# A change to a kernel

A Trainium2 kernel in raw Bass. Each change is traced through the code before it is run; then its result is given, and at the end why.

## The inputs

From the reference program:

~~~python
D_MODEL = 1024
BATCH = 1
SEQ = 256
DEPTH = 2
N_MIXERS = 2
N_ATTN_LAYERS = (DEPTH + 1) // 2
N_SSM_LAYERS = DEPTH // 2
HEAD_DIM = 64
N_HEADS = D_MODEL // (2 * HEAD_DIM)
Q_BLOCK = 128
REL_BUCKETS = 32
REL_MAX_DIST = 128
GROUP_CH = 16
GROUPS = D_MODEL // GROUP_CH
SSM_STATE = 64
SSM_CHUNK = 128
D_FF = 2816
FFN_RESIDUAL = 0.5
PLE_DIM = 256
N_NORMS = 8
RMS_EPS = 1e-6
NEG_INF = -1e30
DEPTH_2 = 1
N_Q_HEADS = 8
N_KV_HEADS = 2
WINDOW = 128
ATT_BLOCK = 128
N_BUCKETS = 32
MAX_DISTANCE = 128
REC_HEADS = 4
REC_KEY_DIM = 128
REC_VAL_DIM = 128
REC_CHUNK = 64
EPS = 1e-6
ATT_Q_W = N_Q_HEADS * HEAD_DIM
ATT_KV_W = N_KV_HEADS * HEAD_DIM
REC_K_W = REC_HEADS * REC_KEY_DIM
REC_V_W = REC_HEADS * REC_VAL_DIM
IN_W = ATT_Q_W + 2 * ATT_KV_W + 2 * REC_K_W + 2 * REC_V_W + 2 * D_MODEL
_drawn_inputs = setup_inputs
def setup_inputs(seed=0):
    out = dict(first_inputs(seed))
    for name, value in second_inputs(seed + 1).items():
        if name != "x":
            out[name + "_2"] = value
    return out
def setup_inputs(seed=0):
    import zlib
    import numpy as np
    out = dict(_drawn_inputs(seed))
    spreads = {}
    factors = {'ssm_lam_re': 64.0,
     'ssm_b_re': 2.856,
     'ssm_b_im': 2.865,
     'ssm_c_re': 2.846,
     'ssm_c_im': 2.875,
     'ssm_b_glu': 8.0,
     'rel_bias_2': 3.139,
     'norm_ffn1_2': 6.564,
     'norm_mix_2': 4.636,
     'attn_sinks_2': 64.0,
     'rec_norm_2': 34.198,
     'norm_ffn2_2': 6.859,
     'norm_ple_2': 64.0,
     'w_ple_gate_2': 2.921}
    for name, (base, spread) in spreads.items():
        noise = np.random.default_rng([zlib.crc32(name.encode()), seed]).standard_normal(out[name].shape)
        drawn = base * np.exp(spread * noise) if base else spread * noise
        out[name] = __import__('jax').numpy.asarray(drawn.astype(out[name].dtype))
    for name, factor in factors.items():
        out[name] = (out[name] * factor).astype(out[name].dtype)
    return out
~~~

## The kernel

This version passes the check below. Parts that the changes do not touch are left out, as marked.

~~~python
import math
from contextlib import ExitStack
import numpy as np
import concourse.bass as bass
from concourse import mybir
D = 1024
S = 256
FF = 2816
NF = FF // 128
U = 2048
HU = U // 2
NRAW = 4
NSPLIT = 4
AHEAD = 3
T = 2
NC = S // T
NG = 23
NROW = 2
MAGIC = 12582912.0
TWO_PI = 6.2831850051879883
class I:
    @staticmethod
    def tensor_tensor(*a, **k):
        return lambda e: e.tensor_tensor(*a, **k)
    @staticmethod
    def tensor_scalar(*a, **k):
        return lambda e: e.tensor_scalar(*a, **k)
    @staticmethod
    def scalar_tensor_tensor(*a, **k):
        return lambda e: e.scalar_tensor_tensor(*a, **k)
    @staticmethod
    def tensor_copy(*a, **k):
        return lambda e: e.tensor_copy(*a, **k)
    @staticmethod
    def tensor_reduce(*a, **k):
        return lambda e: e.tensor_reduce(*a, **k)
    @staticmethod
    def tensor_tensor_scan(*a, **k):
        return lambda e: e.tensor_tensor_scan(*a, **k)
    @staticmethod
    def reciprocal(*a, **k):
        return lambda e: e.reciprocal(*a, **k)
    @staticmethod
    def memset(*a, **k):
        return lambda e: e.memset(*a, **k)
    @staticmethod
    def activation(*a, **k):
        return lambda e: e.activation(*a, **k)
    @staticmethod
    def matmul(*a, **k):
        return lambda e: e.matmul(*a, **k)
    @staticmethod
    def transpose(*a, **k):
        return lambda e: e.transpose(*a, **k)
class Queue:
    def __init__(self, sem):
        self.sem, self.count, self.ops, self.seen = sem, 0, [], {}
    def wait(self, *toks):
        for sem, value in toks:
            if self.seen.get(id(sem), 0) < value:
                self.seen[id(sem)] = value
                self.ops.append(lambda e, s=sem, v=value: e.wait_ge(s, v))
    def do(self, op, *toks):
        self.wait(*toks)
        self.count += 1
        self.ops.append(lambda e: op(e).then_inc(self.sem, 1))
        return (self.sem, self.count)
    def link(self, op, *toks):
        return self.do(op, *toks, (self.sem, self.count))
    def quiet(self, op):
        self.ops.append(op)
    def run(self, e):
        for op in self.ops:
            op(e)
def program(nc, w, rows, cols, pT, b1c, ssm_s, ssm_b, ssm_c, oh, iot, idn, eo, x, out, scr):
    f32, f32r, i32 = mybir.dt.float32, mybir.dt.float32r, mybir.dt.int32
    ALU, ACT, AX = mybir.AluOpType, mybir.ActivationFunctionType, mybir.AxisListType
    MUL, ADD, SUB, MAX = ALU.mult, ALU.add, ALU.subtract, ALU.max
    ctx = ExitStack()
    with ctx:
        def sb(name, shape, dt=f32):
            return ctx.enter_context(nc.sbuf_tensor(name, shape, dt))
        def sem(name):
            return ctx.enter_context(nc.semaphore(name))
# ... lines 85 to 87 left out
        X = sb("X", [128, 2, D])
        xn = sb("xn", [128, 2, D])
        xhi = sb("xhi", [128, 8, S], f32r)
        xlo = sb("xlo", [128, 8, S], f32r)
        hhi = sb("hhi", [128, 4, S], f32r)
        hlo = sb("hlo", [128, 4, S], f32r)
# ... lines 94 to 96 left out
        phi = sb("phi", [128, 2, S], f32r)
        plo = sb("plo", [128, 2, S], f32r)
# ... lines 99 to 102 left out
        SW = 21248
        SC = sb("SC", [128, SW])
        PS = ctx.enter_context(nc.psum_tensor("PS", [128, 8, 512], f32))
        V, A, G, PE, SP = (Queue(sem(n)) for n in ("s_dve", "s_act", "s_pool", "s_pe", "s_sp"))
        s_raw = [sem(f"s_raw{i}") for i in range(NRAW)]
        s_g = [sem(f"s_g{i}") for i in range(NROW)]
        s_out = sem("s_out")
        small = [0]
        def load(dst, src, *toks, q=SP, **kw):
            s = sem(f"s_ld{small[0]}")
            small[0] += 1
            q.wait(*toks)
            q.quiet(lambda e: e.dma_start(dst, src, **kw).then_inc(s, 16))
            return (s, 16)
        n_units = w.shape[0]
        n_half = 2 * n_units
        lo_tok = {}
        pe_done = {}
        loaded = [0]
        split_n = [0]
        def load_unit(u):
            slot = u % NRAW
            if u >= NRAW:
                SP.wait(lo_tok[2 * (u - NRAW) + 1])
            SP.quiet(lambda e: e.dma_start(raw[:, slot, :], w[u]).then_inc(s_raw[slot], 16))
        def split(v):
            u, half, slot = v // 2, v % 2, v % NSPLIT
            src = raw[:, u % NRAW, half * HU:(half + 1) * HU]
            hi, lo = whi[:, slot, :], wlo[:, slot, :]
            there = (s_raw[u % NRAW], 16 * (u // NRAW + 1))
            free = [pe_done[v - NSPLIT]] if v >= NSPLIT else []
            t = A.do(I.activation(hi, src, ACT.Copy), there, *free)
            lo_tok[v] = V.do(I.tensor_tensor(lo, src, hi.bitcast(f32), SUB), t)
            if half and u + NRAW < n_units:
                load_unit(u + NRAW)
        def use(v):
            while split_n[0] <= min(v + AHEAD, n_half - 1):
                split(split_n[0])
                split_n[0] += 1
            PE.wait(lo_tok[v])
            return whi[:, v % NSPLIT, :], wlo[:, v % NSPLIT, :]
        vn = [0]
        def next_half():
            v = vn[0]
            vn[0] += 1
            return (v, *use(v))
        def mm(o, l, r, start, stop):
            PE.quiet(I.matmul(o, l, r, start=start, stop=stop))
        def mm_t(o, l, r, start, stop):
            return PE.do(I.matmul(o, l, r, start=start, stop=stop))
        bf = [[] for _ in range(8)]
        fillers = []
        def fill(n=1):
            for _ in range(n):
                while fillers:
                    try:
                        next(fillers[0])
                        break
                    except StopIteration:
                        fillers.pop(0)
        def drain():
            while fillers:
                fill()
        gn = [0]
        g_free = {}
        g_order = list(range(NG))
        def load_row(i):
            slot = i % NROW
            if i >= NROW:
                SP.wait(g_free[i - NROW])
            SP.quiet(lambda e: e.dma_start(gr[:, slot, :], rows[g_order[i]:g_order[i] + 1, :].to_broadcast([128, D]))
                     .then_inc(s_g[slot], 16))
        def row():
            i = gn[0]
            gn[0] += 1
            return gr[:, i % NROW, :], (s_g[i % NROW], 16 * (i // NROW + 1)), i
        def row_done(i, tok):
            g_free[i] = tok
            if i + NROW < NG:
                load_row(i + NROW)
        stc = [0]
        def stat(n=1):
            stc[0] += n
            assert stc[0] <= 640
            return st[:, stc[0] - n:stc[0]]
        t_id = load(idt[:, :], idn)
        t_x = [load(X[:, h, :], x[0, 128 * h:128 * h + 128, :]) for h in range(2)]
        t_b1 = load(b1t[:, :], b1c)
        t_ct = load(ct[:, :], cols)
        for i in range(NROW):
            load_row(i)
        for u in range(NRAW):
            load_unit(u)
        mh = stat(16)
        t_mh = G.do(I.memset(mh, -0.5))
        def rstd(ss, n, width, tok):
            ms, r = stat(n), stat(n)
            t = G.do(I.tensor_scalar(ms, ss, 1.0 / width, 1e-6, MUL, ADD), *tok)
            t = G.do(I.tensor_tensor(r, ms, mh[:, 0:n], ALU.pow), t, t_mh)
            return r, t
        xt = list(t_x)
        xn_free = [[], []]
        xT_free = []
        xT_tok = []
        def transposed(h, banks, xt_in):
            for kq in range(2):
                b = banks[kq]
                PE.wait(*bf[b], t_id, xt_in)
                for i in range(4):
                    o, a = PS[:, b, 128 * i:128 * i + 128], xn[:, h, 128 * (4 * kq + i):128 * (4 * kq + i) + 128]
                    if i < 3:
                        PE.quiet(I.transpose(o, a, idt[:, :]))
                    else:
                        t = PE.do(I.transpose(o, a, idt[:, :]))
                xn_free[h] = [t]
                p = PS[:, b, :].rearrange("p (k t) -> p k t", k=4)
                hi = xhi[:, 4 * kq:4 * kq + 4, 128 * h:128 * h + 128]
                lo = xlo[:, 4 * kq:4 * kq + 4, 128 * h:128 * h + 128]
                ta = A.do(I.activation(hi, p, ACT.Copy), t, *xT_free)
                tv = V.do(I.tensor_tensor(lo, p, hi.bitcast(f32), SUB), ta)
                bf[b] = [tv]
                xT_tok.append(tv)
        def norm_x():
            g, tg, gi = row()
            xT_tok.clear()
            for h in range(2):
                ss = stat()
                t = A.do(I.activation(xn[:, h, :], X[:, h, :], ACT.Square, accum_out=ss), xt[h], *xn_free[h])
                r, t = rstd(ss, 1, D, [t])
                t = V.do(I.scalar_tensor_tensor(xn[:, h, :], X[:, h, :], r, g, MUL, MUL), t, tg)
                transposed(h, (4 + 2 * h, 5 + 2 * h), t)
            row_done(gi, t)
        def add_normed(y_tok, half_w, y):
            g, tg, gi = row()
            for h in range(2):
                ss = stat()
                src, toks = y(h)
                t = A.do(I.activation(xn[:, h, :], src, ACT.Square, accum_out=ss),
                         *y_tok, *toks, *xn_free[h])
                r, t = rstd(ss, 1, D, [t])
                t = V.do(I.scalar_tensor_tensor(xn[:, h, :], src, r, g, MUL, MUL), t, tg)
                tx = V.do(I.scalar_tensor_tensor(X[:, h, :], xn[:, h, :], half_w, X[:, h, :], MUL, ADD), t, xt[h])
                xt[h] = tx
                xn_free[h] = [tx]
                for b in (2 * h, 2 * h + 1):
                    bf[b] = [t]
            row_done(gi, tx)
        def flat(b):
            return PS[:, b:b + 2, :].rearrange("p a n -> p (a n)")
        def ybank(h):
            return flat(2 * h), []
        def as_half(v, hi, lo, ahi, alo, first, last, base=0, n=D):
            t = None
            for h in range(2):
                l_hi, l_lo = ahi[:, 128 * h:128 * h + 128], alo[:, 128 * h:128 * h + 128]
                for i, (l, r) in enumerate(((l_hi, hi), (l_hi, lo), (l_lo, hi))):
                    for c in range(2):
                        o = PS[:, base + 2 * h + c, :]
                        args = (o, l, r[:, 512 * c:512 * c + 512], first and i == 0, last and i == 2)
                        if h == 1 and i == 2 and c == 1:
                            t = mm_t(*args)
                        else:
                            mm(*args)
            pe_done[v] = t
            return t
        def linear_as(ahi, alo, kts, base=0, toks=()):
            for b in range(base, base + 4):
                PE.wait(*bf[b])
            PE.wait(*toks)
            for k in range(kts):
                v, hi, lo = next_half()
                t = as_half(v, hi, lo, ahi[:, k, :], alo[:, k, :], k == 0, k == kts - 1, base)
                fill()
            return t
        def ws_half(o, k0=0):
            v, hi, lo = next_half()
            hi, lo = (a.rearrange("p (k n) -> p k n", k=8) for a in (hi, lo))
            for k in range(8):
                mm(o, hi[:, k, :], xhi[:, k, :], k == 0, False)
                mm(o, hi[:, k, :], xlo[:, k, :], False, False)
                if k < 7:
                    mm(o, lo[:, k, :], xhi[:, k, :], False, False)
            pe_done[v] = mm_t(o, lo[:, 7, :], xhi[:, 7, :], False, True)
            return pe_done[v]
        h_free = [[] for _ in range(4)]
        sg_free = [[], []]
        hf_free = [[], []]
        def ffn():
            h_tok = {}
            def up(f):
                b = 4 + f % 3
                PE.wait(*bf[b], *xT_tok)
                ws_half(PS[:, b, 0:S])
                t = ws_half(PS[:, b, S:2 * S])
                ts = A.do(I.activation(sg[:, f % 2, :], PS[:, b, 0:S], ACT.Silu), t, *sg_free[f % 2])
                tm = V.do(I.tensor_tensor(hf[:, f % 2, :], PS[:, b, S:2 * S], sg[:, f % 2, :], MUL),
                          ts, *hf_free[f % 2])
                bf[b] = [tm]
                sg_free[f % 2] = [tm]
                th = A.do(I.activation(hhi[:, f % 4, :], hf[:, f % 2, :], ACT.Copy), tm, *h_free[f % 4])
                tl = V.do(I.tensor_tensor(hlo[:, f % 4, :], hf[:, f % 2, :], hhi[:, f % 4, :].bitcast(f32), SUB), th)
                hf_free[f % 2] = [tl]
                h_tok[f] = tl
                fill()
            def down(j):
                for f in (2 * j, 2 * j + 1):
                    v, hi, lo = next_half()
                    if f == 0:
                        for b in range(4):
                            PE.wait(*bf[b])
                    PE.wait(h_tok[f])
                    t = as_half(v, hi, lo, hhi[:, f % 4, :], hlo[:, f % 4, :], f == 0, f == NF - 1)
                    h_free[f % 4] = [t]
                return t
            for j in range(NF // 2):
                up(2 * j)
                up(2 * j + 1)
                if j == NF // 2 - 1:
                    xT_free[:] = [pe_done[vn[0] - 1]]
                if j:
                    down(j - 1)
            return down(NF // 2 - 1)
        def ple(layer, normed):
            prj = SC[:, 0:2 * D].rearrange("p (h n) -> p h n", h=2)
            pr = SC[:, 2 * D:2 * D + 2 * S].rearrange("p (k t) -> p k t", k=2)
            tp = load(pr, pT[layer], *sc_free)
            ta = A.do(I.activation(phi[:, :, :], pr, ACT.Copy), tp, *p_free)
            tv = V.do(I.tensor_tensor(plo[:, :, :], pr, phi[:, :, :].bitcast(f32), SUB), ta)
            t = linear_as(phi, plo, 2, base=4, toks=[tv])
            p_free[:] = [t]
            tc = []
            for h in range(2):
                tc.append(A.do(I.activation(prj[:, h, :], flat(4 + 2 * h), ACT.Copy), t, *sc_free))
                bf[4 + 2 * h] = bf[5 + 2 * h] = [tc[h]]
            norm_x()
            t = linear_as(xhi, xlo, 8, toks=xT_tok)
            xT_free[:] = [t]
            m_tok = []
            for h in range(2):
                ts = A.do(I.activation(xn[:, h, :], flat(2 * h), ACT.Sigmoid), t, *xn_free[h])
                bf[2 * h] = bf[2 * h + 1] = [ts]
                m_tok.append(V.do(I.tensor_tensor(prj[:, h, :], prj[:, h, :], xn[:, h, :], MUL), ts, tc[h]))
                xn_free[h] = [m_tok[h]]
            if normed:
                add_normed([], 1.0, lambda h: (prj[:, h, :], [m_tok[h]]))
            else:
                for h in range(2):
                    xt[h] = V.do(I.tensor_tensor(X[:, h, :], X[:, h, :], prj[:, h, :], ADD), m_tok[h], xt[h])
            sc_free[:] = [xt[0], xt[1]]
        sc_free = []
        p_free = []
        class Cut:
            def __init__(self, at=0):
                self.at = at
            def __call__(self, n):
                self.at += n
                assert self.at <= SW, self.at
                return SC[:, self.at - n:self.at]
        def in128(a):
            return a.rearrange("p (b t) -> p b t", t=128)
        def turned(a):
            return in128(a)[:, :, ::-1]
        def bias_tiles(k, cut, nh, hole):
# ... lines 366 to 370 left out
            t2 = load(ohs[0:32, :], oh, *sc_free)
            PE.wait(*bf[7], t1, t2)
            t = mm_t(PS[0:nh, 7, 0:384], tab[0:32, 0:nh], ohs[0:32, :], True, True)
            t = V.do(I.tensor_copy(vec[0:nh, :], PS[0:nh, 7, 0:384]), t)
# ... lines 375 to 384 left out
        def diff_attention():
# ... lines 386 to 398 left out
            for h in range(8):
                b = 4 + h % 3
                PE.wait(*bf[b], *xT_tok)
                ws_half(PS[:, b, 0:S])
                t = ws_half(PS[:, b, S:2 * S])
                ta = A.do(I.activation(turned(q[:, h, :]), in128(PS[:, b, 0:S]), ACT.Copy, scale=0.125), t, *sc_free)
                tq[h] = A.do(I.activation(kk[:, h, :], PS[:, b, S:2 * S], ACT.Copy), t)
                bf[b] = [tq[h]]
            t = linear_as(xhi, xlo, 8, toks=xT_tok)
            xT_free[:] = [t]
            for h in range(2):
                tvv = A.do(I.activation(vv[:, h, :], flat(2 * h), ACT.Copy), t)
                bf[2 * h] = bf[2 * h + 1] = [tvv]
            pr_free = [[] for _ in range(4)]
            sc_fr = [[] for _ in range(4)]
# ... lines 414 to 418 left out
            for h in range(8):
# ... lines 420 to 446 left out
                pr_free[i0] = pr_free[i1] = [ta[-1]]
                PE.wait(*bf[6], *ta, t_id)
                for c in range(3):
                    o, a = PS[:, 6, 128 * c:128 * c + 128], at[:, h % 2, 128 * c:128 * c + 128]
# ... lines 451 to 453 left out
                bf[6] = [t]
                PE.wait(*bf[7], t, tvv)
                vc = slice(128 * h, 128 * h + 128)
                mm(PS[:, 7, 128:256], aT[:, h % 2, 0:128], vv[:, 0, vc], True, False)
# ... lines 458 to 468 left out
            for c in range(2):
                for h in range(8):
                    vc = slice(128 * h, 128 * h + 128)
                    tn = V.do(I.scalar_tensor_tensor(xn[:, c, vc], o_s[:, c, vc], r[:, 2 * h + c:2 * h + c + 1], g8, MUL, MUL),
                              t, tg8, *xn_free[c])
                transposed(c, (4 + 2 * c, 5 + 2 * c), tn)
            sc_free[:] = [tn, xT_tok[-1], t]
            t = linear_as(xhi, xlo, 8, toks=xT_tok)
            xT_free[:] = [t]
            return t
        ssm = {}
        def small_exp(dst, src, tmp, t):
            kf, r, p = tmp[0:3]
            ki = tmp[3].bitcast(i32)
            t = V.do(I.tensor_scalar(kf, src, 1.4426950408889634, MAGIC, MUL, ADD), t)
            t = V.do(I.tensor_scalar(kf, kf, MAGIC, -126.0, SUB, MAX), t)
            t = V.do(I.tensor_scalar(kf, kf, 127.0, None, ALU.min), t)
            t = V.do(I.scalar_tensor_tensor(r, kf, -0.693145751953125, src, MUL, ADD), t)
            t = V.do(I.scalar_tensor_tensor(r, kf, -1.42860682030941723212e-6, r, MUL, ADD), t)
            c = [1.0 / math.factorial(i) for i in range(9)]
            t = V.do(I.tensor_scalar(p, r, c[8], c[7], MUL, ADD), t)
            for i in range(6, -1, -1):
                t = V.do(I.tensor_tensor(p, p, r, MUL), t)
                t = V.do(I.tensor_scalar(p, p, c[i], None, ADD), t)
            t = V.do(I.tensor_scalar(kf, kf, 127.0, 8388608.0, ADD, MUL), t)
            t = V.do(I.tensor_copy(ki, kf), t)
            return V.do(I.tensor_tensor(dst, p, ki.bitcast(f32), MUL), t)
        def ssm_prep():
# ... lines 497 to 523 left out
            def turns(o, f, t):
                t = ts(o, f, MAGIC, MAGIC, ADD, SUB, t)
                return tt(o, f, o, SUB, t)
# ... lines 527 to 549 left out
            def bc(a):
                return a[:, :, None].to_broadcast([128, 32, 32])
            def cmul(our, oui, xr, xi, zr, zi, toks, last):
                a = tt(our, xr, bc(zr), MUL, *toks)
                b = tt(t1, xi, bc(zi), MUL, *toks, *last)
                a = tt(our, our, t1, SUB, a, b)
                b = tt(oui, xr, bc(zi), MUL, *toks)
                c = tt(t1, xi, bc(zr), MUL, a)
                return [a, tt(oui, oui, t1, ADD, b, c)]
# ... lines 559 to 601 left out
        def s5():
# ... lines 603 to 608 left out
            vr, vi, zr, zi, t1 = (cut(N4) for _ in range(5))
            xr, xi = ([cut(N4) for _ in range(2)] for _ in range(2))
            yy = cut(S)
            pre = ssm["toks"]
            t_io = load(io, iot, *pre)
            tt = lambda o, a, b, op, *k: V.link(I.tensor_tensor(o, a, b, op), *k)
            ts = lambda o, a, s1, s2, o1, o2, *k: V.link(I.tensor_scalar(o, a, s1, s2, o1, o2), *k)
            p4 = lambda a: a.rearrange("p (j n) -> p j n", j=4)
            t_u = []
# ... lines 618 to 638 left out
            for c in range(8):
                i = c % 2
                by = 4 + i
                PE.wait(*bf[0], *bf[1], *bf[2], *bf[3], *bf[by], *t_u, *pre)
                for j in range(4):
                    for k in range(2):
# ... lines 645 to 697 left out
            g1, tg1, gi1 = row()
            g2, tg2, gi2 = row()
            t = linear_as(xhi, xlo, 8, toks=xT_tok)
            z1 = zb[0]
            for h in range(2):
                tz1 = V.link(I.tensor_tensor(z1[:, h, :], flat(2 * h), g1, ADD), t, tg1)
                bf[2 * h] = bf[2 * h + 1] = [tz1]
            row_done(gi1, tz1)
            t = linear_as(xhi, xlo, 8, base=4, toks=xT_tok)
            xT_free[:] = [t]
            m_tok = []
            for h in range(2):
                t2 = V.link(I.tensor_tensor(xn[:, h, :], flat(4 + 2 * h), g2, ADD), t, tg2, *xn_free[h])
                bf[4 + 2 * h] = bf[5 + 2 * h] = [t2]
                t3 = A.do(I.activation(xn[:, h, :], xn[:, h, :], ACT.Sigmoid), t2)
                m_tok.append(V.link(I.tensor_tensor(z1[:, h, :], z1[:, h, :], xn[:, h, :], MUL), t3))
                xn_free[h] = [m_tok[h]]
            row_done(gi2, t2)
            add_normed([], 1.0, lambda h: (z1[:, h, :], [m_tok[h]]))
            sc_free[:] = [xt[0], xt[1]]
        yy2 = sg[:, 0, :]
        yy_free = []
        def mixers():
# ... lines 721 to 745 left out
            def pair_ws():
                b = 4 + pair_ws.n % 3
                pair_ws.n += 1
                PE.wait(*bf[b], *xT_tok)
                ws_half(PS[:, b, 0:S])
                return b, ws_half(PS[:, b, S:2 * S])
# ... lines 752 to 777 left out
            def intra():
                p_free = [[], []]
                tg = t_q
                for s in range(31, -1, -1):
                    i = s % 2
                    n = 32 - s
                    P = c5(pp[i])
# ... lines 785 to 937 left out
            free = [t6, tn, t_a, t_A, *t_s]
            t_sg = []
            for m in range(2):
                t = linear_as(xhi, xlo, 8, toks=xT_tok, base=4 * m)
                for h in range(2):
                    b = 4 * m + 2 * h
                    t_sg.append(A.do(I.activation(sgm[m][:, h, :], flat(b), ACT.Sigmoid), t, *free))
                    bf[b] = bf[b + 1] = [t_sg[-1]]
            xT_free[:] = [t]
# ... lines 947 to 956 left out
            for n in range(8):
# ... lines 958 to 1001 left out
                if n % 2:
# ... lines 1003 to 1005 left out
                    bf[bo] = [tv]
                    t_at[j] = tv
            for h in range(4):
                ta = A.do(I.activation(xhi[:, 4 + h, :], rec[:, h, :], ACT.Copy), *t_re, *xT_free)
                t_r = V.do(I.tensor_tensor(xlo[:, 4 + h, :], rec[:, h, :], xhi[:, 4 + h, :].bitcast(f32), SUB), ta)
            ya = linear_as(xhi[:, 0:4, :], xlo[:, 0:4, :], 4, toks=t_at)
            yb = linear_as(xhi[:, 4:8, :], xlo[:, 4:8, :], 4, base=4, toks=[t_r])
            xT_free[:] = [yb]
            xT_tok.clear()
            for h in range(2):
                t1 = tt(sgm[0][:, h, :], flat(2 * h), sgm[0][:, h, :], MUL, ya, *t_sg)
                t2 = tt(sgm[1][:, h, :], flat(4 + 2 * h), sgm[1][:, h, :], MUL, yb)
                bf[2 * h] = bf[2 * h + 1] = [t1]
                bf[4 + 2 * h] = bf[5 + 2 * h] = [t2]
                t = tt(xn[:, h, :], sgm[0][:, h, :], sgm[1][:, h, :], ADD, t1, t2, *xn_free[h])
                transposed(h, (4 + 2 * h, 5 + 2 * h), t)
            t = linear_as(xhi, xlo, 8, toks=xT_tok)
            xT_free[:] = [t]
            sc_free[:] = [xT_tok[-1], t1, t2]
            for h in range(2):
                xt[h] = tt(X[:, h, :], X[:, h, :], flat(2 * h), ADD, t, xt[h])
                bf[2 * h] = bf[2 * h + 1] = [xt[h]]
        b1snk = sb("snkt", [128, 8])
        lam, le = stat(4), stat(2)
        lv, lp = hf[:, 0, :], hf[:, 1, 0:128]
        tl = load(lv, ssm_s[2].to_broadcast([128, 256]))
        t1 = V.do(I.tensor_tensor(lp[:, 0:64], lv[:, 0:64], lv[:, 64:128], MUL), tl)
        t2 = V.do(I.tensor_tensor(lp[:, 64:128], lv[:, 128:192], lv[:, 192:256], MUL), tl)
        tl = V.do(I.tensor_reduce(lam[:, 0:2], lp.rearrange("p (a b) -> p a b", a=2), AX.X, ADD), t1, t2)
        hf_free[0] = hf_free[1] = [tl]
        tl = A.do(I.activation(le, lam[:, 0:2], ACT.Exp), tl)
        tl = V.do(I.tensor_tensor(lam[:, 2:3], le[:, 0:1], le[:, 1:2], SUB), tl)
        t_lamv = V.do(I.tensor_scalar(lam[:, 3:4], lam[:, 2:3], 0.2, None, ADD), tl)
        lamv = lam[:, 3:4]
        t_snk = load(b1snk[:, :], ssm_s[3].to_broadcast([128, 8]))
        for layer in range(2):
            norm_x()
            if layer == 1:
                fillers.append(ssm_prep())
            t = ffn()
            drain()
            add_normed([t], 0.5, ybank)
            norm_x()
            if layer == 0:
                t = diff_attention()
                add_normed([t], 1.0, ybank)
            else:
                s5()
            norm_x()
            t = ffn()
            add_normed([t], 0.5, ybank)
            ple(layer, True)
        def add_half(t):
            for h in range(2):
                xt[h] = V.do(I.scalar_tensor_tensor(X[:, h, :], flat(2 * h), 0.5, X[:, h, :], MUL, ADD), t, xt[h])
                bf[2 * h] = bf[2 * h + 1] = [xt[h]]
        norm_x()
        add_half(ffn())
        norm_x()
        mixers()
        norm_x()
        add_half(ffn())
        ple(2, False)
        g, tg, gi = row()
        for h in range(2):
            ss = stat()
            t = A.do(I.activation(xn[:, h, :], X[:, h, :], ACT.Square, accum_out=ss), xt[h], *xn_free[h])
            r, t = rstd(ss, 1, D, [t])
            t = V.do(I.scalar_tensor_tensor(xn[:, h, :], X[:, h, :], r, g, MUL, MUL), t, tg)
            SP.wait(t)
            SP.quiet(lambda e, h=h: e.dma_start(out[0, 128 * h:128 * h + 128, :], xn[:, h, :]).then_inc(s_out, 16))
        SP.wait((s_out, 32))
        assert vn[0] == n_half and gn[0] == NG, (vn, n_half, gn)
        block = ctx.enter_context(nc.Block())
        block.sync(SP.run)
        block.gpsimd(G.run)
        block.scalar(A.run)
        block.vector(V.run)
        block.tensor(PE.run)
def pack(i):
    units = []
    def ws(*tiles):
        units.append(np.concatenate([t.reshape(8, 128, 128).transpose(1, 0, 2).reshape(128, HU) for t in tiles], 1))
    def rows_(m, n=1024):
        per = U // n
        k = m.reshape(-1, per, 128, n)
        for j in range(k.shape[0]):
            units.append(k[j].transpose(1, 0, 2).reshape(128, U))
    def ffn(w_in, w_out):
        down = w_out.reshape(NF // 2, 256, D)
        for j in range(NF // 2):
            for f in (2 * j, 2 * j + 1):
                ws(w_in[:, 128 * f:128 * f + 128], w_in[:, FF + 128 * f:FF + 128 * f + 128])
            if j:
                rows_(down[j - 1])
        rows_(down[NF // 2 - 1])
# ... lines 1102 to 1123 left out
    head = lambda h: aq[:, 64 * h:64 * h + 64]
# ... lines 1125 to 1139 left out
def bucket_rows():
    n = np.maximum(255 - np.arange(384), 0)
    nf = np.maximum(n, 1).astype(np.float32)
    large = 16 + (np.log(nf / np.float32(16)) / np.float32(math.log(8)) * np.float32(16)).astype(np.int32)
    b = np.where(n < 16, n, np.minimum(large, 31))
    return (np.arange(32)[:, None] == b[None, :]).astype(np.float32)
# ... lines 1146 to 1169 left out
    def padded(a):
        o = np.zeros((2, 64, 32, 2, 16), np.float32)
        for k in range(2):
            o[k, :, :, k, :] = a.reshape(32, 2, 64, 16)[:, k].transpose(1, 0, 2)
        return o.reshape(128, 32, 32)
# ... lines 1175 to 1185 left out
def kernel(**inputs):
    import concourse.bacc as bacc
    from concourse.bass_utils import run_bass_kernel_spmd
    a = layout(inputs)
    nc = bacc.Bacc("TRN2", target_bir_lowering=False, num_devices=1)
    d = {k: nc.dram_tensor("in_" + k, v.shape, mybir.dt.float32, kind="ExternalInput").ap() for k, v in a.items()}
    out = nc.dram_tensor("out_0", (1, S, D), mybir.dt.float32, kind="ExternalOutput").ap()
    scr = nc.dram_tensor("scratch", (2, 16, 384), mybir.dt.float32).ap()
    program(nc, d["w"], d["rows"], d["cols"], d["pT"], d["b1c"], (d["tab"], d["par"], d["lam"], d["snk"]),
            d["sb"], d["sc"], d["oh"], d["iot"], d["idn"], d["eo"], d["x"], out, scr)
    r = run_bass_kernel_spmd(nc, [{"in_" + k: v for k, v in a.items()}], core_ids=[0])
    return r.results[0]["out_0"]
~~~

## The check

Each version is built for the chip and then run in the instruction-level simulator with its race detector on. The run must end, and the outputs must be finite and agree with the reference within bounds. A version can fail by a data race, a semaphore race, a deadlock, NaN or inf, wrong values, a read of memory that it has not written, or a refusal by the build. The simulator fills memory that was never written with NaN and refuses most reads of bytes that still belong to an earlier tile.

## Change 1, to the kernel above

~~~diff
--- before.py
+++ after.py
@@ -135,17 +135,18 @@
             lo_tok[v] = V.do(I.tensor_tensor(lo, src, hi.bitcast(f32), SUB), t)
             if half and u + NRAW < n_units:
                 load_unit(u + NRAW)
-        def use(v):
-            while split_n[0] <= min(v + AHEAD, n_half - 1):
+        def use(v, now=True):
+            while split_n[0] <= min(v + AHEAD, n_half - 1) and (split_n[0] < NSPLIT or split_n[0] - NSPLIT in pe_done):
                 split(split_n[0])
                 split_n[0] += 1
-            PE.wait(lo_tok[v])
+            if now:
+                PE.wait(lo_tok[v])
             return whi[:, v % NSPLIT, :], wlo[:, v % NSPLIT, :]
         vn = [0]
-        def next_half():
+        def next_half(now=True):
             v = vn[0]
             vn[0] += 1
-            return (v, *use(v))
+            return (v, *use(v, now))
         def mm(o, l, r, start, stop):
             PE.quiet(I.matmul(o, l, r, start=start, stop=stop))
         def mm_t(o, l, r, start, stop):
@@ -185,19 +186,22 @@
             stc[0] += n
             assert stc[0] <= 640
             return st[:, stc[0] - n:stc[0]]
+        t_x = [load(X[:, h, :], x[0, 128 * h:128 * h + 128, :]) for h in range(2)]
         t_id = load(idt[:, :], idn)
-        t_x = [load(X[:, h, :], x[0, 128 * h:128 * h + 128, :]) for h in range(2)]
+        load_row(0)
+        for u in range(2):
+            load_unit(u)
+        for i in range(1, NROW):
+            load_row(i)
+        for u in range(2, NRAW):
+            load_unit(u)
         t_b1 = load(b1t[:, :], b1c)
         t_ct = load(ct[:, :], cols)
-        for i in range(NROW):
-            load_row(i)
-        for u in range(NRAW):
-            load_unit(u)
         mh = stat(16)
         t_mh = G.do(I.memset(mh, -0.5))
-        def rstd(ss, n, width, tok):
+        def rstd(ss, n, width, tok, w=1.0):
             ms, r = stat(n), stat(n)
-            t = G.do(I.tensor_scalar(ms, ss, 1.0 / width, 1e-6, MUL, ADD), *tok)
+            t = G.do(I.tensor_scalar(ms, ss, 1.0 / (width * w * w), 1e-6 / (w * w), MUL, ADD), *tok)
             t = G.do(I.tensor_tensor(r, ms, mh[:, 0:n], ALU.pow), t, t_mh)
             return r, t
         xt = list(t_x)
@@ -222,78 +226,132 @@
                 tv = V.do(I.tensor_tensor(lo, p, hi.bitcast(f32), SUB), ta)
                 bf[b] = [tv]
                 xT_tok.append(tv)
-        def norm_x():
-            g, tg, gi = row()
+        TRB = ((4, 5), (6, 7))
+        def settle(src=None, w=1.0, post=True, hook=None, banks=TRB, make=None):
+            if src and post:
+                g1, tg1, gi1 = row()
+            g2, tg2, gi2 = row()
             xT_tok.clear()
-            for h in range(2):
+            jt = []
+            def half(h):
+                junk = SC[:, SW - 2 * D + D * h:SW - D + D * h]
+                t = None
+                if src:
+                    y, toks, pb = src(h)
+                if src and post:
+                    ss = stat()
+                    t = A.do(I.activation(junk, y, ACT.Square, accum_out=ss), *toks, *sc_free)
+                    ty = V.do(I.tensor_tensor(xn[:, h, :], y, g1, MUL), *toks, tg1, *xn_free[h])
+                    for b in pb:
+                        bf[b] = [t, ty]
+                    yield
+                    r, tr = rstd(ss, 1, D, [t], w)
+                    xt[h] = V.do(I.scalar_tensor_tensor(X[:, h, :], xn[:, h, :], r, X[:, h, :], MUL, ADD), tr, ty, xt[h])
+                    if h:
+                        row_done(gi1, ty)
+                elif src:
+                    xt[h] = V.do(I.scalar_tensor_tensor(X[:, h, :], y, w, X[:, h, :], MUL, ADD), *toks, xt[h])
+                    for b in pb:
+                        bf[b] = [xt[h]]
+                    yield
+                else:
+                    yield
                 ss = stat()
-                t = A.do(I.activation(xn[:, h, :], X[:, h, :], ACT.Square, accum_out=ss), xt[h], *xn_free[h])
-                r, t = rstd(ss, 1, D, [t])
-                t = V.do(I.scalar_tensor_tensor(xn[:, h, :], X[:, h, :], r, g, MUL, MUL), t, tg)
-                transposed(h, (4 + 2 * h, 5 + 2 * h), t)
-            row_done(gi, t)
-        def add_normed(y_tok, half_w, y):
-            g, tg, gi = row()
-            for h in range(2):
-                ss = stat()
-                src, toks = y(h)
-                t = A.do(I.activation(xn[:, h, :], src, ACT.Square, accum_out=ss),
-                         *y_tok, *toks, *xn_free[h])
-                r, t = rstd(ss, 1, D, [t])
-                t = V.do(I.scalar_tensor_tensor(xn[:, h, :], src, r, g, MUL, MUL), t, tg)
-                tx = V.do(I.scalar_tensor_tensor(X[:, h, :], xn[:, h, :], half_w, X[:, h, :], MUL, ADD), t, xt[h])
-                xt[h] = tx
-                xn_free[h] = [tx]
-                for b in (2 * h, 2 * h + 1):
-                    bf[b] = [t]
-            row_done(gi, tx)
+                t = A.do(I.activation(junk, X[:, h, :], ACT.Square, accum_out=ss), xt[h], *sc_free, *([t] if t else []))
+                jt.append(t)
+                r, tr = rstd(ss, 1, D, [t])
+                yield
+                t = V.do(I.scalar_tensor_tensor(xn[:, h, :], X[:, h, :], r, g2, MUL, MUL), tr, tg2, *xn_free[h])
+                if h:
+                    row_done(gi2, t)
+                yield
+                (make or transposed)(h, banks[h], t)
+            halves = [half(0), half(1)]
+            for i, h in enumerate((0, 0, 1, 0, 1, 0, 1, 1)):
+                next(halves[h], None)
+                if i == 4 and hook:
+                    hook()
+            sc_free.extend(jt)
         def flat(b):
             return PS[:, b:b + 2, :].rearrange("p a n -> p (a n)")
-        def ybank(h):
-            return flat(2 * h), []
-        def as_half(v, hi, lo, ahi, alo, first, last, base=0, n=D):
-            t = None
+        def ybank(toks):
+            return lambda h: (flat(2 * h), [toks[h]], (2 * h, 2 * h + 1))
+        def as_run(parts, base=0, by=((), ())):
+            toks = []
             for h in range(2):
-                l_hi, l_lo = ahi[:, 128 * h:128 * h + 128], alo[:, 128 * h:128 * h + 128]
-                for i, (l, r) in enumerate(((l_hi, hi), (l_hi, lo), (l_lo, hi))):
-                    for c in range(2):
-                        o = PS[:, base + 2 * h + c, :]
-                        args = (o, l, r[:, 512 * c:512 * c + 512], first and i == 0, last and i == 2)
-                        if h == 1 and i == 2 and c == 1:
-                            t = mm_t(*args)
-                        else:
-                            mm(*args)
-            pe_done[v] = t
-            return t
-        def linear_as(ahi, alo, kts, base=0, toks=()):
+                PE.wait(*by[h])
+                for v, hi, lo, ahi, alo, first, last in parts:
+                    PE.wait(lo_tok[v])
+                    l_hi, l_lo = ahi[:, 128 * h:128 * h + 128], alo[:, 128 * h:128 * h + 128]
+                    for i, (l, r) in enumerate(((l_hi, hi), (l_hi, lo), (l_lo, hi))):
+                        for c in range(2):
+                            o = PS[:, base + 2 * h + c, :]
+                            args = (o, l, r[:, 512 * c:512 * c + 512], first and i == 0, last and i == 2)
+                            if i == 2 and c == 1:
+                                t = mm_t(*args)
+                            else:
+                                mm(*args)
+                    if h:
+                        pe_done[v] = t
+                toks.append(t)
+            return toks
+        def linear_as(ahi, alo, kts, base=0, toks=(), head=1, tail=1, by_half=False):
             for b in range(base, base + 4):
                 PE.wait(*bf[b])
-            PE.wait(*toks)
-            for k in range(kts):
-                v, hi, lo = next_half()
-                t = as_half(v, hi, lo, ahi[:, k, :], alo[:, k, :], k == 0, k == kts - 1, base)
+            groups = [list(range(head))] + [[k] for k in range(head, kts - tail)] + [list(range(kts - tail, kts))]
+            for ks in filter(None, groups):
+                parts = []
+                for k in ks:
+                    v, hi, lo = next_half(len(ks) == 1)
+                    parts.append((v, hi, lo, ahi[:, k, :], alo[:, k, :], k == 0, k == kts - 1))
+                if by_half and len(ks) > 1:
+                    t = as_run(parts, base, (toks[:2], toks[2:]))
+                else:
+                    PE.wait(*toks)
+                    t = as_run(parts, base)
                 fill()
             return t
-        def ws_half(o, k0=0):
-            v, hi, lo = next_half()
+        def ws_mm(o, hi, lo, c=slice(0, S)):
             hi, lo = (a.rearrange("p (k n) -> p k n", k=8) for a in (hi, lo))
             for k in range(8):
-                mm(o, hi[:, k, :], xhi[:, k, :], k == 0, False)
-                mm(o, hi[:, k, :], xlo[:, k, :], False, False)
+                mm(o, hi[:, k, :], xhi[:, k, c], k == 0, False)
+                mm(o, hi[:, k, :], xlo[:, k, c], False, False)
                 if k < 7:
-                    mm(o, lo[:, k, :], xhi[:, k, :], False, False)
-            pe_done[v] = mm_t(o, lo[:, 7, :], xhi[:, 7, :], False, True)
+                    mm(o, lo[:, k, :], xhi[:, k, c], False, False)
+            return mm_t(o, lo[:, 7, :], xhi[:, 7, c], False, True)
+        def ws_half(o):
+            v, hi, lo = next_half()
+            pe_done[v] = ws_mm(o, hi, lo)
             return pe_done[v]
+        def ws_first(banks):
+            parts = []
+            for b in banks:
+                for n in range(2):
+                    parts.append((b, n, *next_half(False)))
+            t = {}
+            for h in range(2):
+                PE.wait(*xT_tok[2 * h:2 * h + 2])
+                for b, n, v, hi, lo in parts:
+                    PE.wait(lo_tok[v], *bf[b])
+                    a = S * n + 128 * h
+                    t[b] = ws_mm(PS[:, b, a:a + 128], hi, lo, slice(128 * h, 128 * h + 128))
+                    if h:
+                        pe_done[v] = t[b]
+            return t
         h_free = [[] for _ in range(4)]
         sg_free = [[], []]
         hf_free = [[], []]
         def ffn():
             h_tok = {}
+            first = ws_first((4, 5))
             def up(f):
                 b = 4 + f % 3
-                PE.wait(*bf[b], *xT_tok)
-                ws_half(PS[:, b, 0:S])
-                t = ws_half(PS[:, b, S:2 * S])
+                if f < 2:
+                    t = first[b]
+                else:
+                    PE.wait(*bf[b], *xT_tok)
+                    ws_half(PS[:, b, 0:S])
+                    t = ws_half(PS[:, b, S:2 * S])
                 ts = A.do(I.activation(sg[:, f % 2, :], PS[:, b, 0:S], ACT.Silu), t, *sg_free[f % 2])
                 tm = V.do(I.tensor_tensor(hf[:, f % 2, :], PS[:, b, S:2 * S], sg[:, f % 2, :], MUL),
                           ts, *hf_free[f % 2])
@@ -305,15 +363,22 @@
                 h_tok[f] = tl
                 fill()
             def down(j):
+                last = j == NF // 2 - 1
+                parts = []
                 for f in (2 * j, 2 * j + 1):
-                    v, hi, lo = next_half()
+                    v, hi, lo = next_half(not last)
                     if f == 0:
                         for b in range(4):
                             PE.wait(*bf[b])
                     PE.wait(h_tok[f])
-                    t = as_half(v, hi, lo, hhi[:, f % 4, :], hlo[:, f % 4, :], f == 0, f == NF - 1)
-                    h_free[f % 4] = [t]
-                return t
+                    parts.append((v, hi, lo, hhi[:, f % 4, :], hlo[:, f % 4, :], f == 0, f == NF - 1))
+                    if not last:
+                        h_free[f % 4] = [as_run(parts)[1]]
+                        parts = []
+                if last:
+                    t = as_run(parts)
+                    h_free[2 * j % 4] = h_free[(2 * j + 1) % 4] = [t[1]]
+                    return t
             for j in range(NF // 2):
                 up(2 * j)
                 up(2 * j + 1)
@@ -322,33 +387,32 @@
                 if j:
                     down(j - 1)
             return down(NF // 2 - 1)
-        def ple(layer, normed):
-            prj = SC[:, 0:2 * D].rearrange("p (h n) -> p h n", h=2)
+        def ple_start(layer):
             pr = SC[:, 2 * D:2 * D + 2 * S].rearrange("p (k t) -> p k t", k=2)
             tp = load(pr, pT[layer], *sc_free)
             ta = A.do(I.activation(phi[:, :, :], pr, ACT.Copy), tp, *p_free)
-            tv = V.do(I.tensor_tensor(plo[:, :, :], pr, phi[:, :, :].bitcast(f32), SUB), ta)
-            t = linear_as(phi, plo, 2, base=4, toks=[tv])
-            p_free[:] = [t]
+            t_p[:] = [V.do(I.tensor_tensor(plo[:, :, :], pr, phi[:, :, :].bitcast(f32), SUB), ta)]
+        t_p = []
+        def ple(y, w, post, normed, last=None):
+            prj = SC[:, 0:2 * D].rearrange("p (h n) -> p h n", h=2)
+            tpj = linear_as(phi, plo, 2, base=4, toks=t_p, head=2, tail=0)
+            p_free[:] = [tpj[1]]
             tc = []
-            for h in range(2):
-                tc.append(A.do(I.activation(prj[:, h, :], flat(4 + 2 * h), ACT.Copy), t, *sc_free))
-                bf[4 + 2 * h] = bf[5 + 2 * h] = [tc[h]]
-            norm_x()
-            t = linear_as(xhi, xlo, 8, toks=xT_tok)
-            xT_free[:] = [t]
+            def keep():
+                for h in range(2):
+                    tc.append(A.do(I.activation(prj[:, h, :], flat(4 + 2 * h), ACT.Copy), tpj[h], *sc_free))
+                    bf[4 + 2 * h] = bf[5 + 2 * h] = [tc[h]]
+            settle(y, w, post, hook=keep, banks=((0, 1), (2, 3)))
+            t = linear_as(xhi, xlo, 8, base=4, toks=xT_tok, head=4, tail=2, by_half=True)
+            xT_free[:] = [t[1]]
             m_tok = []
             for h in range(2):
-                ts = A.do(I.activation(xn[:, h, :], flat(2 * h), ACT.Sigmoid), t, *xn_free[h])
-                bf[2 * h] = bf[2 * h + 1] = [ts]
+                ts = A.do(I.activation(xn[:, h, :], flat(4 + 2 * h), ACT.Sigmoid), t[h], *xn_free[h])
+                bf[4 + 2 * h] = bf[5 + 2 * h] = [ts]
                 m_tok.append(V.do(I.tensor_tensor(prj[:, h, :], prj[:, h, :], xn[:, h, :], MUL), ts, tc[h]))
                 xn_free[h] = [m_tok[h]]
-            if normed:
-                add_normed([], 1.0, lambda h: (prj[:, h, :], [m_tok[h]]))
-            else:
-                for h in range(2):
-                    xt[h] = V.do(I.tensor_tensor(X[:, h, :], X[:, h, :], prj[:, h, :], ADD), m_tok[h], xt[h])
-            sc_free[:] = [xt[0], xt[1]]
+            settle(lambda h: (prj[:, h, :], [m_tok[h]], ()), 1.0, normed, make=last)
+            sc_free.extend([xt[0], xt[1]])
         sc_free = []
         p_free = []
         class Cut:
@@ -405,9 +469,9 @@
                 tq[h] = A.do(I.activation(kk[:, h, :], PS[:, b, S:2 * S], ACT.Copy), t)
                 bf[b] = [tq[h]]
             t = linear_as(xhi, xlo, 8, toks=xT_tok)
-            xT_free[:] = [t]
+            xT_free[:] = [t[1]]
             for h in range(2):
-                tvv = A.do(I.activation(vv[:, h, :], flat(2 * h), ACT.Copy), t)
+                tvv = A.do(I.activation(vv[:, h, :], flat(2 * h), ACT.Copy), t[h])
                 bf[2 * h] = bf[2 * h + 1] = [tvv]
             pr_free = [[] for _ in range(4)]
             sc_fr = [[] for _ in range(4)]
@@ -473,8 +537,8 @@
                               t, tg8, *xn_free[c])
                 transposed(c, (4 + 2 * c, 5 + 2 * c), tn)
             sc_free[:] = [tn, xT_tok[-1], t]
-            t = linear_as(xhi, xlo, 8, toks=xT_tok)
-            xT_free[:] = [t]
+            t = linear_as(xhi, xlo, 8, toks=xT_tok, head=4, tail=2, by_half=True)
+            xT_free[:] = [t[1]]
             return t
         ssm = {}
         def small_exp(dst, src, tmp, t):
@@ -609,7 +673,7 @@
             vr, vi, zr, zi, t1 = (cut(N4) for _ in range(5))
             xr, xi = ([cut(N4) for _ in range(2)] for _ in range(2))
             yy = cut(S)
-            pre = ssm["toks"]
+            pre = ssm["toks"] + sc_free
             t_io = load(io, iot, *pre)
             tt = lambda o, a, b, op, *k: V.link(I.tensor_tensor(o, a, b, op), *k)
             ts = lambda o, a, s1, s2, o1, o2, *k: V.link(I.tensor_scalar(o, a, s1, s2, o1, o2), *k)
@@ -700,21 +764,22 @@
             t = linear_as(xhi, xlo, 8, toks=xT_tok)
             z1 = zb[0]
             for h in range(2):
-                tz1 = V.link(I.tensor_tensor(z1[:, h, :], flat(2 * h), g1, ADD), t, tg1)
+                tz1 = V.link(I.tensor_tensor(z1[:, h, :], flat(2 * h), g1, ADD), t[h], tg1)
                 bf[2 * h] = bf[2 * h + 1] = [tz1]
             row_done(gi1, tz1)
-            t = linear_as(xhi, xlo, 8, base=4, toks=xT_tok)
-            xT_free[:] = [t]
+            t = linear_as(xhi, xlo, 8, base=4, toks=xT_tok, tail=2)
+            xT_free[:] = [t[1]]
             m_tok = []
             for h in range(2):
-                t2 = V.link(I.tensor_tensor(xn[:, h, :], flat(4 + 2 * h), g2, ADD), t, tg2, *xn_free[h])
+                t2 = V.link(I.tensor_tensor(xn[:, h, :], flat(4 + 2 * h), g2, ADD), t[h], tg2, *xn_free[h])
                 bf[4 + 2 * h] = bf[5 + 2 * h] = [t2]
                 t3 = A.do(I.activation(xn[:, h, :], xn[:, h, :], ACT.Sigmoid), t2)
                 m_tok.append(V.link(I.tensor_tensor(z1[:, h, :], z1[:, h, :], xn[:, h, :], MUL), t3))
                 xn_free[h] = [m_tok[h]]
             row_done(gi2, t2)
-            add_normed([], 1.0, lambda h: (z1[:, h, :], [m_tok[h]]))
-            sc_free[:] = [xt[0], xt[1]]
+            sc_free[:] = []
+            settle(lambda h: (z1[:, h, :], [m_tok[h]], ()))
+            sc_free.extend([xt[0], xt[1]])
         yy2 = sg[:, 0, :]
         yy_free = []
         def mixers():
@@ -938,7 +1003,7 @@
             free = [t6, tn, t_a, t_A, *t_s]
             t_sg = []
             for m in range(2):
-                t = linear_as(xhi, xlo, 8, toks=xT_tok, base=4 * m)
+                t = linear_as(xhi, xlo, 8, toks=xT_tok, base=4 * m)[1]
                 for h in range(2):
                     b = 4 * m + 2 * h
                     t_sg.append(A.do(I.activation(sgm[m][:, h, :], flat(b), ACT.Sigmoid), t, *free))
@@ -1008,8 +1073,8 @@
             for h in range(4):
                 ta = A.do(I.activation(xhi[:, 4 + h, :], rec[:, h, :], ACT.Copy), *t_re, *xT_free)
                 t_r = V.do(I.tensor_tensor(xlo[:, 4 + h, :], rec[:, h, :], xhi[:, 4 + h, :].bitcast(f32), SUB), ta)
-            ya = linear_as(xhi[:, 0:4, :], xlo[:, 0:4, :], 4, toks=t_at)
-            yb = linear_as(xhi[:, 4:8, :], xlo[:, 4:8, :], 4, base=4, toks=[t_r])
+            ya = linear_as(xhi[:, 0:4, :], xlo[:, 0:4, :], 4, toks=t_at)[1]
+            yb = linear_as(xhi[:, 4:8, :], xlo[:, 4:8, :], 4, base=4, toks=[t_r])[1]
             xT_free[:] = [yb]
             xT_tok.clear()
             for h in range(2):
@@ -1019,13 +1084,12 @@
                 bf[4 + 2 * h] = bf[5 + 2 * h] = [t2]
                 t = tt(xn[:, h, :], sgm[0][:, h, :], sgm[1][:, h, :], ADD, t1, t2, *xn_free[h])
                 transposed(h, (4 + 2 * h, 5 + 2 * h), t)
-            t = linear_as(xhi, xlo, 8, toks=xT_tok)
-            xT_free[:] = [t]
+            t = linear_as(xhi, xlo, 8, toks=xT_tok, head=4, tail=2, by_half=True)
+            xT_free[:] = [t[1]]
             sc_free[:] = [xT_tok[-1], t1, t2]
-            for h in range(2):
-                xt[h] = tt(X[:, h, :], X[:, h, :], flat(2 * h), ADD, t, xt[h])
-                bf[2 * h] = bf[2 * h + 1] = [xt[h]]
+            return t
         b1snk = sb("snkt", [128, 8])
+        settle()
         lam, le = stat(4), stat(2)
         lv, lp = hf[:, 0, :], hf[:, 1, 0:128]
         tl = load(lv, ssm_s[2].to_broadcast([128, 256]))
@@ -1039,41 +1103,29 @@
         lamv = lam[:, 3:4]
         t_snk = load(b1snk[:, :], ssm_s[3].to_broadcast([128, 8]))
         for layer in range(2):
-            norm_x()
             if layer == 1:
                 fillers.append(ssm_prep())
             t = ffn()
             drain()
-            add_normed([t], 0.5, ybank)
-            norm_x()
+            settle(ybank(t), 0.5)
             if layer == 0:
                 t = diff_attention()
-                add_normed([t], 1.0, ybank)
+                settle(ybank(t))
             else:
                 s5()
-            norm_x()
+            ple_start(layer)
             t = ffn()
-            add_normed([t], 0.5, ybank)
-            ple(layer, True)
-        def add_half(t):
-            for h in range(2):
-                xt[h] = V.do(I.scalar_tensor_tensor(X[:, h, :], flat(2 * h), 0.5, X[:, h, :], MUL, ADD), t, xt[h])
-                bf[2 * h] = bf[2 * h + 1] = [xt[h]]
-        norm_x()
-        add_half(ffn())
-        norm_x()
-        mixers()
-        norm_x()
-        add_half(ffn())
-        ple(2, False)
-        g, tg, gi = row()
-        for h in range(2):
-            ss = stat()
-            t = A.do(I.activation(xn[:, h, :], X[:, h, :], ACT.Square, accum_out=ss), xt[h], *xn_free[h])
-            r, t = rstd(ss, 1, D, [t])
-            t = V.do(I.scalar_tensor_tensor(xn[:, h, :], X[:, h, :], r, g, MUL, MUL), t, tg)
+            ple(ybank(t), 0.5, True, True)
+        t = ffn()
+        settle(ybank(t), 0.5, False)
+        t = mixers()
+        settle(ybank(t), 1.0, False)
+        ple_start(2)
+        t = ffn()
+        def store(h, banks, t):
             SP.wait(t)
-            SP.quiet(lambda e, h=h: e.dma_start(out[0, 128 * h:128 * h + 128, :], xn[:, h, :]).then_inc(s_out, 16))
+            SP.quiet(lambda e: e.dma_start(out[0, 128 * h:128 * h + 128, :], xn[:, h, :]).then_inc(s_out, 16))
+        ple(ybank(t), 0.5, False, False, last=store)
         SP.wait((s_out, 32))
         assert vn[0] == n_half and gn[0] == NG, (vn, n_half, gn)
         block = ctx.enter_context(nc.Block())
~~~

### Trace

1. The hunks in order:
   - `use`/`next_half` gain `now`, and a guard on `pe_done`.
   - The start loads are reordered. `rstd` gains `w`.
   - `settle` replaces `norm_x` and `add_normed`. It uses junk in SC columns 19200 to 21247, `xn`, `X`, the rows, `bf` and `sc_free`.
   - `as_run` and `linear_as` return one token per half. `ws_mm` and `ws_first` split the first ffn matmuls by token half in banks 4 and 5. The last `down` is grouped.
   - `ple` is split into `ple_start` and `ple`; the gate moves to banks 4-7 and its transposes to banks 0-3.
   - diff_attention, s5 and mixers index the token lists. The driver ends in `store`.

2. Can `use` skip a split that is needed? Take `head=4`, halves v to v+3. `use(v)` splits up to v+3, which needs v-1 in `pe_done`; that half was finished by the previous call. `use(v+1)` wants v+4, but v is not done, so it stops. `lo_tok[v..v+3]` all exist, and `as_run` waits on each. The next call catches up. The first trip has `split_n` 0 to 3, below NSPLIT. `ws_first` takes four halves in the same way, and the last `down` takes two. No split on ACT waits for a matmul that needs a later split.

3. Groups of `linear_as`: 8, 4, 2 gives [0..3],[4],[5],[6,7]; the default gives [0],[1]..[6],[7]; kts 2, head 2, tail 0 gives [0,1] and empties, which `filter` drops. Start is set at k=0 and stop at kts-1 for both halves. The h=0 token sits on the last matmul of banks base, base+1. The Trainium skill's TensorE page says matmuls complete in program order, so it covers both banks.

4. Does `ws_first` lose sums when four groups share a bank? Bank 4 gets columns 0-127, 256-383, then 128-255, 384-511. Each start clears the bank's written bits, but each earlier group is complete by then and its data stays. `t[b]` ends as the token of n=1, h=1, after all four groups. Sound.

5. Rows and `rstd`. `settle(src)` takes two rows, and NROW is 2, so both loads are already queued before either `row_done`. The order of gains is unchanged: post gain, then next norm gain. With w=0.5 the mean becomes ms/0.25 and the power -0.5 gives 0.5/sqrt(ms), eps scaled too. The value matches `half_w`. Final use count: each old `norm_x` and `add_normed` has one `row()` in its place, and the final norm is the g2 of the last settle.

6. Order in `settle`: the half sequence 0,0,1,0,1,0,1,1 gives four steps to each half; `hook` runs after h=1's second step, before h=0's transposes. `xT_tok` is cleared and filled as two tokens of h=0, then two of h=1, so `toks[:2]` and `xT_tok[0:2]` are right. `xn` is written by `ty` behind `xn_free`, read into X, and rewritten only behind `tr`, which follows the square of the new X. Closed.

7. For diff_attention, `by_half` needs a cleared `xT_tok` before its two `transposed` calls. The lines just before that loop are left out. Mixers clears it in print.

8. Junk in SC. The first square of layer 1's settle runs after `drain()`, with `sc_free` not holding `ssm["toks"]`. Could it hit ssm_prep's buffers? Those cuts are left out. In print s5 cuts nine N4 pieces plus 256 and waits `ssm["toks"] + sc_free`, so later s5 work is behind the junk. For `z1`, if its cut comes before those nine pieces, it lies lower in SC; the line is not printed. `sc_free[:] = []` before s5's settle leaves `m_tok[h]`, and the V chain through `link` plus the PE token of the linear lies behind it. No fault is shown.

9. `ple`: `pr` sits at SC 2048-2559, loaded behind `sc_free`; phi and plo are behind `p_free`. The projection fills banks 4-7 and `keep` evacuates them with `tpj[h]`; the gate linear waits `bf[4..7]`, set to `tc`. Transposes go to banks 0,1 and 2,3 after `bf[b] = [t, ty]`. SP's load waits only on tokens already issued. No deadlock.

10. PSUM readers in `settle` with `post`: `t = A.do(I.activation(junk, y, ACT.Square, accum_out=ss), *toks, *sc_free)` and `ty = V.do(I.tensor_tensor(xn[:, h, :], y, g1, MUL), *toks, tg1, *xn_free[h])`. For `settle(ybank(t), 0.5)` after the layer-0 ffn, y is `flat(0)`, banks 0 and 1, all 128 partitions. Is there an order between them? `ty` does not wait `t`, and `t` does not wait `ty`. Both become ready at the same PE token `toks[0]`. The other waits, on `tg1`, `xn_free` and old `sc_free`, concern work finished long before.

11. The removed `add_normed` is the comparison: its DVE read of `src` waited on `r, t = rstd(...)`, itself behind the ACT square. That wait is gone. The Trainium skill's PSUM page states that ScalarE and VectorE on one bank and quadrant at once collide, two reads included, with wrong data returned. Here both stream 1024 columns over banks 0 and 1 from the same moment. The pair recurs in h=1 on banks 2 and 3, and after every post-normed ffn and diff_attention. Where y is `prj` or `z1` it is SBUF and harmless.

12. Other new PSUM overlaps: ACT reads banks 0,1 while PE fills 2,3, which are different banks. In `ple`, `keep` reads banks 4-7 on ACT only. Nothing more collides.

13. Weighing: the lookahead, grouping, gains and buffer reuse close on the printed lines. The one visible fault is the unordered pair of ACT and DVE reads of the same PSUM banks, met at the first `settle(ybank(t), 0.5)`. The bytes are only read, so a detector that looks only for a write in the pair would let it through. The forecast is a bank conflict, with real doubt on that point.

Verdict before the run: it fails with a data race (chance of passing: 45 in 100).

### Result

The version failed with a data race.

~~~text
PsumBankConflict: PSUM bank conflict (core 0): DVE READ(PS) and the earlier Activation READ(PS) both use PSUM bank 0, partitions 0-31, and nothing orders them: the earlier instruction is Activation instruction #120 and engine DVE is only synchronized with Activation instructions through #119.
Prior Instruction I-1134 : ACT Activation wait:S[s_act]>=2 out=[dt.float32@SC_set+19200:[[21248, 128], [1, 1024]], dt.float32@st_set+28:[[640, 128], [1, 1]]] in=[dt.float32@PS_set:[[4096, 128], [1, 1024]], 0, 1, 0] func=ActivationFunctionType.Square  update:S[s_act]++1
Current Instruction I-3380 : DVE TensorTensor wait:S[s_g1]>=16 out=[dt.float32@xn_set:[[2048, 128], [1, 1024]]] in=[dt.float32@PS_set:[[4096, 128], [1, 1024]], dt.float32@gr_set+1024:[[2048, 128], [1, 1024]]] op=AluOpType.mult  update:S[s_dve]++1
~~~

## Trying a fix

Steps 10 and 11 found this fault. The earlier reader, Activation #120, is I-1134, the Square writing SC at 19200; the current reader, I-3380, is `ty`, synchronized only through #119. `ty` has to wait for `t` wherever `pb` names PSUM banks.

~~~diff
--- before.py
+++ after.py
@@ -242,5 +242,5 @@
                     ss = stat()
                     t = A.do(I.activation(junk, y, ACT.Square, accum_out=ss), *toks, *sc_free)
-                    ty = V.do(I.tensor_tensor(xn[:, h, :], y, g1, MUL), *toks, tg1, *xn_free[h])
+                    ty = V.do(I.tensor_tensor(xn[:, h, :], y, g1, MUL), *toks, *([t] if pb else []), tg1, *xn_free[h])
                     for b in pb:
                         bf[b] = [t, ty]
~~~

With `t` among its waits, the DVE read of banks 0 and 1, or 2 and 3, follows the finished Square, and `bf` still holds both tokens. The callers with `prj` or `z1` pass an empty `pb` and stay unordered over SBUF, where two reads are harmless. No cycle arises, since the Square waits only on earlier work. The risks are the left-out SC cuts under the junk columns and the unseen clearing of `xT_tok` in diff_attention; a pass is more likely. Chance of passing: 77 in 100.

The patched version passed the check.

The run confirms that the one wait closes the reported conflict and that no second fault shows in the check; the patched version was not run on a chip. The patch cures the fault. It gives up the overlap of the Square and the multiply for PSUM inputs, including the overlap that work on different banks would allow, and keeps it for `prj` and `z1`. The forecast's risks in `diff_attention` and the SC cuts rested on left-out lines.

## Why change 1 failed

The deciding rule is on the Trainium skill's PSUM page: ScalarE and VectorE on one bank and quadrant at once collide, reads against reads included, with an error and wrong data. Before the change `add_normed` read `src` on DVE only behind `rstd`, which waited on the square. The version with change 1 would fail so on a chip where the two reads are in one bank and quadrant at the same time.

The trace in hindsight. The forecast was right, and steps 10 and 11 decided it. Step 5 is false in "`settle(src)` takes two rows": with `post=False` it takes one, as in four calls near the end; the assert on `NG` still holds. Step 9 is false for the last `ple` in "after `bf[b] = [t, ty]`": there `bf[b] = [xt[h]]`. The result settles the doubt in step 13: the detector reports two reads of one bank. Steps 7 and 8 rested on left-out lines of `diff_attention`, `ssm_prep` and `s5`; the patched version keeps that code, and its run shows no fault there in the simulator.

To carry over. When a change drops a wait between two of TensorE, ScalarE and VectorE, check that their accesses to any PSUM bank and quadrant that both touch are still ordered, since two reads there also conflict.
